# A change to a kernel

A Trainium2 kernel in raw Bass. Each change is traced through the code before it is run; then its result is given, and at the end why.

## The inputs

From the reference program:

~~~python
D_MODEL = 2048
BATCH = 1
SEQ = 512
DEPTH = 2
DEC_BATCH = 1
DEC_SEQ = 64
PAST_LEN = 512
CHUNK = 64
Q_BLOCK = 128
N_A_LAYERS = DEPTH // 2
N_B_LAYERS = DEPTH - N_A_LAYERS
FOX_HEADS = 16
FOX_HEAD_DIM = D_MODEL // FOX_HEADS
FOX_WIDTH = FOX_HEADS * FOX_HEAD_DIM
FOX_IN = 4 * FOX_WIDTH + FOX_HEADS
FOX_FORGET_BIAS = 3.0
MLA_HEADS = 16
Q_LORA_RANK = 512
KV_LORA_RANK = 512
QK_NOPE_DIM = 128
QK_ROPE_DIM = 64
V_HEAD_DIM = 128
MLA_WIDTH = MLA_HEADS * V_HEAD_DIM
MLA_IN = Q_LORA_RANK + MLA_WIDTH
MLA_SCALE = (QK_NOPE_DIM + QK_ROPE_DIM) ** -0.5
FOX_SCALE = FOX_HEAD_DIM ** -0.5
ROPE_THETA = 10000.0
NORM_EPS = 1e-6
NEG_INF = -1e30
kernel_name = 'yoco_fox_mla_streaming_encoder'
~~~

The reference program's inputs, by name, type and shape:

~~~text
x_prompt: float32 [1, 512, 2048]
x_sample: float32 [1, 64, 2048]
cache_fox_k: float32 [1, 1, 512, 16, 128]
cache_fox_v: float32 [1, 1, 512, 16, 128]
cache_fox_logf: float32 [1, 1, 512, 16]
cache_mla_ckv: float32 [1, 512, 512]
cache_mla_krope: float32 [1, 512, 64]
fox_norm_g: float32 [1, 2048]
fox_w_in: float32 [1, 2048, 8208]
fox_b_f: float32 [1, 16]
fox_q_norm_g: float32 [1, 128]
fox_k_norm_g: float32 [1, 128]
fox_w_out: float32 [1, 2048, 2048]
kv_norm_g: float32 [2048]
mla_w_dkv: float32 [2048, 576]
mla_ckv_norm_g: float32 [512]
mla_krope_norm_g: float32 [64]
mla_w_ukv: float32 [512, 16, 256]
mla_knope_norm_g: float32 [128]
mla_norm_g: float32 [1, 2048]
mla_w_in: float32 [1, 2048, 2560]
mla_qa_norm_g: float32 [1, 512]
mla_w_uq: float32 [1, 512, 16, 192]
mla_qnope_norm_g: float32 [1, 128]
mla_qrope_norm_g: float32 [1, 64]
mla_w_out: float32 [1, 2048, 2048]
~~~

## The kernel

This version passes the check below. Parts that the changes do not touch are left out, as marked.

~~~python
from contextlib import ExitStack
import numpy as np
import concourse.bass as bass
from concourse import mybir
F32 = mybir.dt.float32
F32R = mybir.dt.float32r
BF16 = mybir.dt.bfloat16
ALU = mybir.AluOpType
ACT = mybir.ActivationFunctionType
AX = mybir.AxisListType
P = 128
D_MODEL, SEQ, NEW, PAST = 2048, 512, 64, 512
# ... lines 13 to 21 left out
NT = SEQ // P
TT = NT + 1
SM = NT
KT = D_MODEL // P
LT = LAT // P
UK = 2
# ... lines 28 to 32 left out
    def __init__(self, sem, per=1, unit=1, credit=0, ahead=0):
        self.sem, self.per, self.unit, self.credit, self.ahead = sem, per, unit, credit, ahead
    def grant(self, eng):
        eng.sem_inc(self.sem, self.credit * self.unit)
    def wait(self, eng, step, k):
        v = (step * self.per + k + self.credit + self.ahead) * self.unit
        if not isinstance(v, int) or v > 0:
            eng.wait_ge(self.sem, v)
# ... lines 41 to 53 left out
class Core:
    def __init__(self, nc, ctx, dram):
# ... lines 56 to 61 left out
        self.bank = [ctx.enter_context(nc.psum_tensor(f"bank{b}", [P, 512], F32)) for b in range(8)]
        self.used = []
# ... lines 64 to 75 left out
    def sem(self, name, per=1, unit=1, credit=0, ahead=0):
        handle = self.nc.alloc_semaphore(name)
        self.used.append(handle)
# ... lines 79 to 88 left out
class Gemm:
    def __init__(self, c, tag, src, steps_, units, kk, n, raw, act, gain, place, slots=2, wplace=None):
        self.slots = slots
        self.c, self.src, self.steps, self.units, self.kk, self.n, self.raws = c, src, steps_, units, kk, n, raw
        self.hi, self.lo, self.smp = act
        self.gain = gain
        assert units % raw == 0 or raw >= units * steps_
        self.raw = [place(f"{tag}_raw{i}", [P, kk, n]) for i in range(raw)]
        place = wplace or place
        self.whi = [place(f"{tag}_whi{i}", [P, kk, n], F32R) for i in range(slots)]
        self.wlo = [place(f"{tag}_wlo{i}", [P, kk, n], F32R) for i in range(slots)]
        self.arrived = [c.sem(f"{tag}_arrived{i}", units // raw, 16) for i in range(raw)]
        self.w_hi = c.sem(f"{tag}_w_hi", units)
        self.w_lo = c.sem(f"{tag}_w_lo", units)
        self.used = c.sem(f"{tag}_used", units)
        self.done = c.sem(f"{tag}_done", NT)
    def load(self, eng, h, u):
        self.w_lo.wait(eng, h, u - self.raws + 1)
        eng.dma_start(self.raw[u % self.raws][:], self.src[h, u]).then_inc(self.arrived[u % self.raws].sem, 16)
    def make_hi(self, eng, h, u):
        self.arrived[u % self.raws].wait(eng, h, u // self.raws + 1)
        self.used.wait(eng, h, u - self.slots + 1)
        raw, hi = self.raw[u % self.raws], self.whi[u % self.slots]
        if self.gain is None:
            op = eng.activation(hi[:], raw[:], ACT.Copy)
        else:
            for k in range(self.kk):
                K = u * self.kk + k
                op = eng.activation(hi[:, k, :], raw[:, k, :], ACT.Copy, scale=self.gain[:, K:K + 1])
        op.then_inc(self.w_hi.sem, 1)
    def make_lo(self, eng, h, u):
        self.w_hi.wait(eng, h, u + 1)
        raw, hi, lo = self.raw[u % self.raws], self.whi[u % self.slots], self.wlo[u % self.slots]
        hi32 = hi[:].bitcast(F32)
        if self.gain is None:
            op = eng.tensor_tensor(lo[:], raw[:], hi32, ALU.subtract)
        else:
            for k in range(self.kk):
                K = u * self.kk + k
                op = eng.scalar_tensor_tensor(lo[:, k, :], raw[:, k, :], self.gain[:, K:K + 1], hi32[:, k, :],
                                              ALU.mult, ALU.subtract)
        op.then_inc(self.w_lo.sem, 1)
    def multiply(self, eng, h, u, t):
        out = self.c.bank[t][:, 0:self.n]
        whi, wlo = self.whi[u % self.slots], self.wlo[u % self.slots]
        first, last = u == 0, u == self.units - 1
        for k in range(self.kk):
            K = u * self.kk + k
            if t < SM:
                a_hi, a_lo = self.hi[:, K, t * P:(t + 1) * P], self.lo[:, K, t * P:(t + 1) * P]
                pairs = [(a_hi, whi), (a_hi, wlo), (a_lo, whi)]
            else:
                pairs = [(self.smp[:, K, :], whi), (self.smp[:, K, :], wlo)]
            for i, (a, w) in enumerate(pairs):
                op = eng.matmul(out, a, w[:, k, :], start=(first and k == 0 and i == 0),
                                stop=(last and k == self.kk - 1 and i == len(pairs) - 1))
        if t == SM:
            op.then_inc(self.used.sem, 1)
        elif last:
            op.then_inc(self.done.sem, 1)
def three(hi_a, lo_a, hi_b, lo_b):
    return [(hi_a, hi_b), (hi_a, lo_b), (lo_a, hi_b)]
class Transposer:
    def __init__(self, c, tag, src, act, ident, kt, banks=(0, 1, 2, 3), smp_banks=(4, 5), order=None):
        self.banks, self.smp_banks, self.order = banks, smp_banks, order
        self.c, self.src, self.ident, self.kt = c, src, ident, kt
        self.hi, self.lo, self.smp = act
# ... lines 156 to 171 left out
    def views(self, b, ks, s):
        if not s:
            k = ks[0]
            return self.c.bank[b][:, :], self.hi[:, k, :], self.lo[:, k, :]
        src = self.c.bank[b][:, 0:4 * NEW].rearrange("p (k t) -> p k t", k=4)
        return src, self.smp[:, ks[0]:ks[0] + 4, 0:NEW], self.smp[:, ks[0]:ks[0] + 4, NEW:2 * NEW]
    def pe(self, eng, part=slice(None)):
# ... lines 179 to 190 left out
    def act(self, eng, part=slice(None)):
        for i, b, ks, s, _ in self.jobs()[part]:
            src, hi, lo = self.views(b, ks, s)
            eng.wait_ge(self.turned.sem, i + 1)
            eng.activation(hi, src, ACT.Copy).then_inc(self.hi_out.sem, 1)
    def dve(self, eng, part=slice(None)):
        for i, b, ks, s, _ in self.jobs()[part]:
            src, hi, lo = self.views(b, ks, s)
            eng.wait_ge(self.hi_out.sem, i + 1)
            eng.tensor_tensor(lo, src, hi.bitcast(F32), ALU.subtract).then_inc(self.lo_out.sem, 1)
class Front:
    AHEAD = {0: (1,), 6: (2, 3), 11: (4, 5), 16: (6, 7)}
    FORGET = {0: (0,), 1: (1,), 2: (2, 3), 3: (4, 5), 4: (6, 7)}
    UNITS = KT // UK
    def __init__(self, c, K, H, free_at):
        self.c, self.K = c, K
        self.hi, self.lo, self.smp = K.act
        self.xt = [c.at(f"a_xt{u}", [P, UK, SEQ + NEW], F32, c.Y + u * 4608) for u in range(self.UNITS)]
# ... lines 209 to 213 left out
        self.sq = [place(f"a_sq{i}", [P, UK, SEQ + NEW]) for i in range(2)]
        self.acc, self.sum = place("a_acc", [P, UK, SEQ + NEW]), place("a_sum", [P, SEQ + NEW])
        self.wf, self.wfs = place("a_wf", [P, KT, HEADS]), place("a_wfs", [P, KT, 48], F32R)
        self.rb = place("a_rb", [P, TT, HEADS])
        assert place.cur[0] <= H.scratch_end
        place = c.packer(free_at)
        self.lf = place("a_lf", [HEADS, TIME])
        self.ss, self.half = place("a_ss", [P, TT]), place("a_half", [P, TT])
# ... lines 222 to 227 stand in the diff
        self.zero, self.decay_out = s("a_zero"), s("a_decay_out")
        self.f_mm, self.f_mv, self.f_sum = s("a_f_mm"), s("a_f_mv"), s("a_f_sum")
        self.ss_mm, self.ss_out, self.root, self.rows = s("a_ss_mm"), s("a_ss_out"), s("a_root"), s("a_rows")
        self.row_mm, self.scaled = s("a_row_mm"), s("a_scaled")
# ... lines 232 to 239 stand in the diff
            if u == 1:
                sp.dma_start(self.wf[:], d["w_f"]).then_inc(self.wf_in.sem, 16)
        sp.dma_start(K.ident[:], d["ident"]).then_inc(self.consts.sem, 16)
        for dst, name in K.loads:
# ... lines 244 to 253 left out
    def pool(self, pool):
        pool.memset(self.ss[:], 1.0).then_inc(self.zero.sem, 1)
        pool.memset(self.half[:], -0.5).then_inc(self.zero.sem, 1)
        pool.memset(self.wfs[:].bitcast(F32), 0.0).then_inc(self.zero.sem, 1)
        pool.wait_ge(self.added.sem, self.UNITS - 1)
        pool.wait_ge(self.zero.sem, 3)
# ... lines 260 to 265 stand in the diff
        act_.activation(self.hi[:, k, :], self.xt[u][:, :, 0:SEQ], ACT.Copy)
        act_.activation(self.smp[:, k, 0:NEW], self.xt[u][:, :, SEQ:], ACT.Copy).then_inc(self.x_hi.sem, 1)
    def act_square(self, act_, u):
        if u >= 2:
            act_.wait_ge(self.added.sem, max(u - 2, 1))
        act_.activation(self.sq[u % 2][:], self.xt[u][:], ACT.Square).then_inc(self.squared.sem, 1)
# ... lines 272 to 279 left out
        act_.activation(self.fbs[:, 0, :], b[6][0:HEADS, NEW:2 * NEW], ACT.Copy).then_inc(self.f_mv.sem, 1)
        act_.activation(self.fbs[:, 1, :], b[6][32:32 + HEADS, 0:NEW], ACT.Copy).then_inc(self.f_mv.sem, 1)
        act_.activation(self.fbs[:, 2, :], b[6][32:32 + HEADS, NEW:2 * NEW], ACT.Copy).then_inc(self.f_mv.sem, 1)
    def act_soft(self, act_):
        act_.wait_ge(self.f_sum.sem, 6)
# ... lines 285 to 290 stand in the diff
        dve.tensor_tensor(self.lo[:, k, :], self.xt[u][:, :, 0:SEQ], self.hi[:, k, :].bitcast(F32), ALU.subtract)
        dve.tensor_tensor(self.smp[:, k, NEW:2 * NEW], self.xt[u][:, :, SEQ:], self.smp[:, k, 0:NEW].bitcast(F32),
                          ALU.subtract).then_inc(self.x_lo.sem, 1)
    def dve_add(self, dve, u):
        dve.wait_ge(self.squared.sem, u + 1)
# ... lines 296 to 300 left out
        if u == self.UNITS - 1:
            dve.wait_ge(self.added.sem, u)
            dve.tensor_tensor(self.sum[:], self.acc[:, 0, :], self.acc[:, 1, :], ALU.add).then_inc(self.added.sem, 1)
    def dve_forget_weights(self, dve):
        gain = self.K.g_fox[:].rearrange("p (k o) -> p k o", o=1).broadcast_to([P, KT, HEADS])
        dve.wait_ge(self.wf_in.sem, 16)
        dve.tensor_tensor(self.wf[:], self.wf[:], gain, ALU.mult).then_inc(self.wf_g.sem, 1)
        dve.wait_ge(self.wf_hi.sem, 1)
        dve.tensor_tensor(self.wfs[:, :, 32:48], self.wf[:], self.wfs[:, :, 0:HEADS].bitcast(F32),
                          ALU.subtract).then_inc(self.wf_lo.sem, 1)
# ... lines 311 to 340 left out
    def dve_scan(self, dve):
        z, e, lf, F, one = self.z, self.e, self.lf, self.F, self.one
        dve.wait_ge(self.soft.sem, 2)
        dve.scalar_tensor_tensor(lf[:, 0:SEQ], z[:, 0:SEQ], 0.0, e[:, 0:SEQ], ALU.min, ALU.subtract).then_inc(self.logs.sem, 1)
        dve.scalar_tensor_tensor(lf[:, SEQ + PAST:], z[:, SEQ:], 0.0, e[:, SEQ:], ALU.min, ALU.subtract).then_inc(self.logs.sem, 1)
        dve.wait_ge(self.logs.sem, 2)
        dve.wait_ge(self.zero.sem, 4)
        dve.tensor_tensor_scan(F[:, 0:SEQ], one[:, 0:SEQ], lf[:, 0:SEQ], 0.0, ALU.mult, ALU.add).then_inc(self.scan.sem, 1)
# ... lines 349 to 354 stand in the diff
        pe.wait_ge(self.wf_lo.sem, 1)
        for k in range(u * UK, (u + 1) * UK):
            for i, a in enumerate((self.hi, self.lo)):
                op = pe.matmul(b[5][0:48, :], self.wfs[:, k, :], a[:, k, :], start=(k == 0 and i == 0),
                               stop=(k == KT - 1 and i == 1))
        if u == self.UNITS - 1:
            op.then_inc(self.f_mm.sem, 1)
        for k in range(u * UK, (u + 1) * UK):
            op = pe.matmul(b[6][0:48, 0:2 * NEW], self.wfs[:, k, :], self.smp[:, k, :], start=(k == 0), stop=(k == KT - 1))
        if u == self.UNITS - 1:
            op.then_inc(self.f_mm.sem, 1)
    def pe_sums(self, pe):
        pe.wait_ge(self.added.sem, self.UNITS)
        pe.wait_ge(self.gain_in.sem, 17)
        for t in range(TT):
            n = rows(t)
            op = pe.matmul(self.c.bank[7][0:n, t:t + 1], self.sum[:, t * P:t * P + n], self.K.one_col[:, :],
                           start=True, stop=True)
        op.then_inc(self.ss_mm.sem, 1)
    def pe_rows(self, pe):
        I = self.K.ident
        pe.wait_ge(self.rows.sem, 1)
# ... lines 377 to 382 left out
class Consts:
    def __init__(self, c):
# ... lines 385 to 392 left out
        self.one_col = place("one_col", [P, 1])
# ... lines 394 to 401 left out
        self.act = (c.at("x_hi", [P, KT, SEQ], F32R, c.X), c.at("x_lo", [P, KT, SEQ], F32R, c.X + 32768),
                    c.at("x_smp", [P, KT, 2 * NEW], F32R, c.X + 65536))
class FoxHead:
# ... lines 405 to 409 left out
    def __init__(self, c, K, place):
        self.c, self.K = c, K
        self.jobs = {n: (s, i) for i, (n, s) in enumerate(zip(self.NAMES, self.SLOTS))}
        self.slots = {False: dict(zip(self.NAMES, self.SLOTS)), True: dict(zip(self.NAMES, self.LAST))}
        self.raw = place("b_raw", [P, TT, 4, HD])
# ... lines 415 to 429 left out
        self.pt = [(place(f"b_pt{j}hi", [P, SEQ - f], F32R), place(f"b_pt{j}lo", [P, SEQ - f], F32R))
# ... lines 431 to 433 left out
        self.on = place("b_on", [NEW, HD])
# ... lines 435 to 485 left out
    def split_views(self, name):
# ... lines 487 to 498 left out
        if name[0] == "p":
            j = int(name[1])
            hi, lo = self.pt[j]
            a = j * P - self.first[j]
            return [(b[:, j * P:], hi[:, a:], lo[:, a:])]
        raise KeyError(name)
    def act_split(self, eng, g, name):
# ... lines 506 to 510 left out
        for src, hi, lo in self.split_views(name):
            op = eng.activation(hi, src, ACT.Copy)
        op.then_inc(self.hi_done.sem, 1)
    def dve_split(self, eng, g, name):
        self.hi_done.wait(eng, g, self.SPLITS.index(name) + 1)
        if name == "cache_k":
            eng.tensor_tensor(self.nklo[:, 0:PAST], self.ck[:], self.nkhi[:, 0:PAST].bitcast(F32),
                              ALU.subtract).then_inc(self.ck_lo.sem, 1)
            return
        for src, hi, lo in self.split_views(name):
            op = eng.tensor_tensor(lo, src, hi.bitcast(F32), ALU.subtract)
        self.release(op, name)
    def act_take(self, eng, h, t, gemm):
        if t < SM:
            gemm.done.wait(eng, h, t + 1)
            eng.activation(self.raw[:, t, :, :], self.c.bank[t][:, :].rearrange("p (s d) -> p s d", s=4),
                           ACT.Copy, scale=self.K.rstd0[:, t:t + 1]).then_inc(self.took.sem, 1)
        else:
            gemm.used.wait(eng, h, gemm.units)
# ... lines 530 to 534 left out
        raw = self.raw[0:NEW, SM, :, :].rearrange("p s d -> p (s d)")
# ... lines 536 to 538 left out
    def act_squares(self, eng, g):
        self.took_smp.wait(eng, g, 1)
        self.took.wait(eng, g, NT)
        for n, t in ((P, slice(0, NT)), (NEW, slice(SM, TT))):
            op = eng.activation(self.qk2[0:n, t, :, :], self.raw[0:n, t, 0:2, :], ACT.Square)
        op.then_inc(self.sq.sem, 1)
    def act_values(self, eng, g):
        for n, t in ((P, slice(0, NT)), (NEW, slice(SM, TT))):
# ... lines 547 to 550 left out
    def act_tanh(self, eng, g):
        for n, t in ((P, slice(0, NT)), (NEW, slice(SM, TT))):
            op = eng.activation(self.gate[0:n, t, :], self.raw[0:n, t, 3, :], ACT.Tanh, scale=0.5)
        op.then_inc(self.tanh.sem, 1)
    def act_exp(self, eng, g, name):
        b = self.bank(name)
        if name in ("sa", "sb"):
            i = ("sa", "sb").index(name)
            self.negmax.wait(eng, g, TT)
            op = eng.activation(self.pn[:, i * 288:(i + 1) * 288], b[0:NEW, 0:288], ACT.Exp, bias=self.nm[0:NEW, SM:TT],
                                scale=-1.0, accum_out=self.r2[:, i:i + 1])
        else:
            i = int(name[1])
            self.negmax.wait(eng, g, NT - i)
            op = eng.activation(self.p[i][:], b[:, 0:(i + 1) * P], ACT.Exp, bias=self.nm[:, i:i + 1],
                                scale=-1.0, accum_out=self.rs[:, i:i + 1])
# ... lines 567 to 577 left out
        src = self.bank("on")[NEW:2 * NEW, 0:256].rearrange("p (a d) -> p a d", a=2)
# ... lines 579 to 582 left out
    def dve_sums(self, eng, g):
        self.sq.wait(eng, g, 1)
        for n, t in ((P, slice(0, NT)), (NEW, slice(SM, TT))):
# ... lines 586 to 590 left out
    def dve_norm(self, eng, g):
        self.rst.wait(eng, g, 1)
        for t in range(TT):
            for s, gain in ((0, self.K.gq), (1, self.K.gk)):
                x = self.raw[0:rows(t), t, s, :]
                op = eng.scalar_tensor_tensor(x, x, self.rstd[0:rows(t), 2 * t + s:2 * t + s + 1], gain[0:rows(t), :],
                                              ALU.mult, ALU.mult)
        op.then_inc(self.normed.sem, 1)
    def dve_values(self, eng, g):
        self.v_hi.wait(eng, g, 1)
        for n, t in ((P, slice(0, NT)), (NEW, slice(SM, TT))):
            op = eng.tensor_tensor(self.v[0:n, t, 1, :], self.raw[0:n, t, 2, :], self.v[0:n, t, 0, :].bitcast(F32),
                                   ALU.subtract)
# ... lines 604 to 611 left out
    def dve_max(self, eng, g, name):
# ... lines 613 to 618 left out
        if name in ("sa", "sb"):
            i = ("sa", "sb").index(name)
            x, lo = b[0:NEW, 0:288], self.sn_lo[:, i * 288:(i + 1) * 288]
            self.sn_moved.wait(eng, g, i + 1)
            eng.tensor_tensor(lo, lo, self.decay_new[:, i * 288:(i + 1) * 288], ALU.add).then_inc(self.sn_added.sem, 1)
# ... lines 624 to 652 left out
        src = self.bank("on")[0:NEW, 0:256].rearrange("p (a d) -> p a d", a=2)
        self.release(eng.tensor_tensor(self.on_sum[:], src, self.on_lo[:], ALU.add), "on")
# ... lines 655 to 658 left out
    def pe_job(self, eng, g, name):
        K, b = self.K, self.bank(name)
# ... lines 661 to 665 left out
        elif name in ("q", "k"):
            for t in range(NT):
                op = eng.transpose(b[:, t * P:(t + 1) * P], self.raw[:, t, "qk".index(name), :], K.ident[:, :])
        elif name in ("s0", "s1", "s2", "s3"):
# ... lines 670 to 673 left out
            q = slice(i * P, (i + 1) * P)
            for m, (x, y) in enumerate(three(self.qhi, self.qlo, self.khi, self.klo)):
                op = eng.matmul(b[:, 0:n], x[:, q], y[:, 0:n], start=(m == 0), stop=(m == 2))
        elif name in ("sa", "sb"):
            i = ("sa", "sb").index(name)
            k = slice(i * 288, (i + 1) * 288)
# ... lines 680 to 693 left out
        elif name == "o":
# ... lines 695 to 697 left out
            for j in range(NT):
                f = self.first[j]
                for m, (x, y) in enumerate(three(self.v[:, j, 0, :], self.v[:, j, 1, :], *self.pt[j])):
# ... lines 701 to 716 left out
def block_b(c, K, proj):
# ... lines 718 to 720 left out
    G = Gemm(c, "b", d["w_fox"], HEADS, KT // UK, UK, 512, RAW_FOX, act, K.g_fox, place)
    H = FoxHead(c, K, place)
    A = Front(c, K, H, place.cur[0])
# ... lines 724 to 727 left out
    with nc.Block() as block:
        @block.sync
        def _(sp):
            def body(h, last, g):
# ... lines 732 to 745 left out
                if h is not None:
# ... lines 747 to 753 left out
                    else:
                        A.sp_end(sp)
# ... lines 756 to 760 left out
                    if g is None:
                        A.sp_logf(sp)
            A.sp_start(sp, G)
# ... lines 764 to 767 left out
            for u in range(proj.G.raws):
                G.w_lo.wait(sp, HEADS - 1, U - proj.G.raws + u + 1)
# ... lines 770 to 776 left out
            sp.wait_ge(A.out.sem, 32)
        @block.gpsimd
        def _(pool):
# ... lines 780 to 784 left out
            A.pool(pool)
            pool.wait_ge(A.consts.sem, A.n_const)
# ... lines 787 to 803 left out
        def _(act_):
            def body(h, last, g):
                for s in range(5 * U):
                    if g is None:
                        for u in A.AHEAD.get(s, ()):
                            A.act_x(act_, u)
                    if h is not None and (s == 0 or (s > 5 and s % 5 == 1)) and not (last and s // 5 == U - 1):
                        n = s // 5 + 1
                        G.make_hi(act_, h + n // U if n >= U else h, n % U)
                    if g is None:
                        if s == 0:
                            A.act_square(act_, 0)
                        for u in A.AHEAD.get(s, ()):
                            A.act_square(act_, u)
                        if s == 0:
                            A.act_forget_weights(act_)
                        if s == 26:
                            A.act_logits(act_)
                            A.act_soft(act_)
                        if s == 31:
                            act_.activation(H.warm[:], K.one_col[:], ACT.Tanh)
                    if h is not None and last and s == 5 * (U - 1):
                        G.used.wait(act_, h, U - 1)
# ... lines 827 to 829 left out
                    if h is None and s == 5 * (U - 2) + 1:
                        proj.G.make_hi(act_, 0, U - 1)
                    if g is not None:
# ... lines 833 to 841 left out
                        for name, slot in H.slots[h is None].items():
                            if slot + 1 == s:
# ... lines 844 to 862 left out
                                if name == "ont" and h is None:
                                    H.wait_out_of(act_, g, name)
                                    proj.split_new_hi(act_, U - 1)
                                    proj.G.make_hi(act_, 1, 0)
                    if h is not None and s >= 5 * (U - 1) + 1:
                        t = s - 5 * (U - 1) - 1
                        if t == 0 and g is None:
                            act_.wait_ge(A.root.sem, 1)
                        if t == 0 and g is not None:
                            H.v_lo.wait(act_, g, 1)
                            H.gated.wait(act_, g, 1)
                            H.out.wait(act_, g, 4)
# ... lines 875 to 883 stand in the diff
                body(h, False, h - 1)
            body(HEADS - 1, True, HEADS - 2)
            H.wait_out_of(act_, HEADS - 2, "ont")
            body(None, True, HEADS - 1)
        @block.vector
        def _(dve):
            for bank_free in H.free:
                bank_free.grant(dve)
            dve.memset(K.one_col[:], 1.0).then_inc(A.gain_in.sem, 1)
            def body(h, last, g):
                for s in range(5 * U):
                    if g is None:
                        for u in A.AHEAD.get(s, ()):
                            A.dve_x(dve, u)
                        if s == 26:
                            A.dve_mean_squares(dve)
                    if h is not None and (s == 0 or (s > 5 and s % 5 == 1)) and not (last and s // 5 == U - 1):
                        n = s // 5 + 1
                        G.make_lo(dve, h + n // U if n >= U else h, n % U)
                    if g is None:
                        for u in A.AHEAD.get(s, ()):
                            A.dve_add(dve, u)
                        if s == 0:
                            A.dve_forget_weights(dve)
                        if s == 26:
                            A.dve_rows(dve)
                            A.dve_logits(dve)
                            A.dve_soft(dve)
                        if s == 31:
                            A.dve_scan(dve)
# ... lines 914 to 917 left out
                    if h is None and s == 5 * (U - 2) + 1:
                        proj.G.make_lo(dve, 0, U - 1)
                    if g is not None:
# ... lines 921 to 931 left out
                        for name, slot in H.slots[h is None].items():
                            if slot + 1 == s:
# ... lines 934 to 945 left out
                                elif name == "ont" and h is None:
                                    proj.split_new_lo(dve, U - 1)
                                    proj.G.make_lo(dve, 1, 0)
                        if s == H.slots[h is None]["sb"] + 3:
# ... lines 950 to 958 stand in the diff
                body(h, False, h - 1)
            body(HEADS - 1, True, HEADS - 2)
            body(None, True, HEADS - 1)
        @block.tensor
        def _(pe):
            def body(h, last, g):
# ... lines 965 to 980 stand in the diff
                            if u == 4:
                                A.pe_sums(pe)
                        if g is None and (u, t) == (5, 2):
                            A.pe_rows(pe)
                    else:
# ... lines 986 to 990 left out
                        proj.multiply(pe, u, t)
# ... lines 992 to 1001 left out
class OutProj:
    def __init__(self, c, K, tag, w, o, act, resid, base, finish, raw, lead, gplace=None, fplace=None):
# ... lines 1004 to 1006 left out
        self.G = Gemm(c, tag, w, D_MODEL // 512, KT // UK, UK, 512, raw, act, None, gplace or place)
# ... lines 1008 to 1017 left out
    def split_hi(self, act_, u):
        hi, _, smp = self.act
        k = slice(u * UK, (u + 1) * UK)
        act_.activation(hi[:, k, :], self.o[:, k, 0:SEQ], ACT.Copy)
        act_.activation(smp[:, k, 0:NEW], self.o[:, k, SEQ:SEQ + NEW], ACT.Copy).then_inc(self.hi_o.sem, 1)
        self.G.make_hi(act_, 0, u)
    def split_rows_hi(self, act_, u):
        k = slice(u * UK, (u + 1) * UK)
        act_.activation(self.act[0][:, k, :], self.o[:, k, 0:SEQ], ACT.Copy).then_inc(self.hi_o.sem, 1)
    def split_new_hi(self, act_, u):
        k = slice(u * UK, (u + 1) * UK)
        act_.activation(self.act[2][:, k, 0:NEW], self.o[:, k, SEQ:SEQ + NEW], ACT.Copy).then_inc(self.hi_o.sem, 1)
    def split_rows_lo(self, dve, u):
        hi, lo, _ = self.act
        k = slice(u * UK, (u + 1) * UK)
        dve.wait_ge(self.hi_o.sem, u + 1)
        dve.tensor_tensor(lo[:, k, :], self.o[:, k, 0:SEQ], hi[:, k, :].bitcast(F32), ALU.subtract).then_inc(self.lo_o.sem, 1)
    def split_new_lo(self, dve, u):
        smp = self.act[2]
        k = slice(u * UK, (u + 1) * UK)
        dve.wait_ge(self.hi_o.sem, u + 2)
        dve.tensor_tensor(smp[:, k, NEW:2 * NEW], self.o[:, k, SEQ:SEQ + NEW], smp[:, k, 0:NEW].bitcast(F32),
                          ALU.subtract).then_inc(self.lo_o.sem, 1)
    def split_o_lo(self, eng, u):
        hi, lo, smp = self.act
        k = slice(u * UK, (u + 1) * UK)
        eng.wait_ge(self.hi_o.sem, u + 1)
        eng.tensor_tensor(lo[:, k, :], self.o[:, k, 0:SEQ], hi[:, k, :].bitcast(F32), ALU.subtract)
        eng.tensor_tensor(smp[:, k, NEW:2 * NEW], self.o[:, k, SEQ:SEQ + NEW], smp[:, k, 0:NEW].bitcast(F32),
                          ALU.subtract).then_inc(self.lo_o.sem, 1)
    def split_lo(self, dve, u):
        hi, lo, smp = self.act
        k = slice(u * UK, (u + 1) * UK)
        dve.wait_ge(self.hi_o.sem, u + 1)
        dve.tensor_tensor(lo[:, k, :], self.o[:, k, 0:SEQ], hi[:, k, :].bitcast(F32), ALU.subtract)
        dve.tensor_tensor(smp[:, k, NEW:2 * NEW], self.o[:, k, SEQ:SEQ + NEW], smp[:, k, 0:NEW].bitcast(F32),
                          ALU.subtract).then_inc(self.lo_o.sem, 1)
        self.G.make_lo(dve, 0, u)
    def multiply(self, pe, u, t):
        if t == 0:
            self.G.w_lo.wait(pe, 0, u + 1)
            pe.wait_ge(self.lo_o.sem, u + 1)
        if t == SM and self.lead and u == self.G.units - 1:
            pe.wait_ge(self.lo_o.sem, u + 2)
        self.G.multiply(pe, 0, u, t)
# ... lines 1063 to 1065 left out
    def load_res(self, sp, n):
        if n >= 2:
            self.rows_out.wait(sp, n - 2, TT)
        for q, t in ((P, slice(0, NT)), (NEW, slice(SM, TT))):
            sp.dma_start(self.res[n % 2][0:q, t, :],
                         self.resid[0:q, t, n * 512:(n + 1) * 512]).then_inc(self.res_in[n % 2].sem, 16)
    def block(self):
        c, G, F, res, tmp = self.c, self.G, self.finish, self.res, self.tmp
# ... lines 1074 to 1076 left out
        with c.nc.Block() as block:
# ... lines 1078 to 1105 left out
            def _(act_):
                for n in range(N):
                    for u in left[n]:
                        if n == 0:
                            self.split_hi(act_, u)
                        elif u:
                            G.make_hi(act_, n, u)
# ... lines 1113 to 1116 left out
                    if n + 1 < N:
                        if left[n]:
                            G.make_hi(act_, n + 1, 0)
                    elif self.ahead:
                        self.ahead.make_hi(act_, 0, 0)
                    G.used.wait(act_, n, U)
# ... lines 1123 to 1127 left out
            def _(dve):
                for n in range(N):
                    for u in left[n]:
                        if n == 0:
                            self.split_lo(dve, u)
                        elif u:
                            G.make_lo(dve, n, u)
                        if n == N - 1 and u:
                            F.dve_unit(dve, u - 1)
                    if n + 1 < N:
                        if left[n]:
                            G.make_lo(dve, n + 1, 0)
                    elif self.ahead:
                        self.ahead.make_lo(dve, 0, 0)
# ... lines 1142 to 1154 left out
            def _(pe):
                for n in range(N):
                    for u in left[n]:
                        for t in self.tiles(n, u):
                            if n == 0:
                                self.multiply(pe, u, t)
                                continue
                            if t == self.tiles(n, u)[0]:
                                G.w_lo.wait(pe, n, u + 1)
                            if u == 0:
                                rows_out.wait(pe, n - 1, t + 1)
                            G.multiply(pe, n, u, t)
# ... lines 1167 to 1169 left out
class FinishC:
    def __init__(self, c, K, tag, place, rows_out):
        self.c, self.K, self.rows_out = c, K, rows_out
# ... lines 1173 to 1182 left out
    def sp_step(self, sp, n):
        self.rows_out.wait(sp, n, TT)
        for q, t in ((P, slice(0, NT)), (NEW, slice(SM, TT))):
# ... lines 1186 to 1193 left out
        K = self.K
# ... lines 1195 to 1238 left out
    def pe_tail(self, pe, ahead):
        for u in range(self.EARLY):
            ahead.w_lo.wait(pe, 0, u + 1)
# ... lines 1242 to 1306 left out
def block_de(c, K, S, fin, Gd, Gf):
# ... lines 1308 to 1320 left out
    raw = place("d_raw", [P, TT, LAT + ROPE])
# ... lines 1322 to 1329 left out
    M = 2 * TT
# ... lines 1331 to 1414 left out
    with nc.Block() as block:
        @block.sync
        def _(sp):
# ... lines 1418 to 1424 left out
            for G, n in seq:
                for u in left(G, n):
# ... lines 1427 to 1447 left out
                    if (G, n, u) == (Ge, 6, 0):
                        Gm.w_lo.wait(sp, 4, U)
# ... lines 1450 to 1457 left out
        def _(pool):
# ... lines 1459 to 1481 left out
            for i, (t, a) in enumerate(((S.cos, 0), (S.sin, H2), (S.cos, H2), (S.sin, 0))):
                gain = S.gqr[:, a:a + H2].rearrange("p (o d) -> p o d", o=1).broadcast_to([P, M, H2])
                pool.tensor_tensor(flat(tab[:, i, :, :, :]), flat(t[:]), gain, ALU.mult).then_inc(e_init.sem, 1)
# ... lines 1485 to 1490 left out
        def _(act_):
            def take(G, n):
                if G is Ge:
# ... lines 1494 to 1502 left out
                    G.used.wait(act_, n, G.units)
                    act_.activation(x[0:NEW, :, SM, :], c.bank[SM][NEW:2 * NEW, 0:2 * BR].rearrange("p (h d) -> p h d", h=2),
                                    ACT.Copy).then_inc(e_took_lo.sem, 1)
                elif G is Gd or n == 0:
# ... lines 1507 to 1511 left out
                    for t in range(NT):
                        G.done.wait(act_, n, t + 1)
                        act_.activation(raw[:, t, a:a + w], c.bank[t][:, 0:w], ACT.Copy,
                                        scale=K.rstd1[:, t:t + 1]).then_inc(took.sem, 1)
                    G.used.wait(act_, n, U)
                    act_.activation(raw[0:NEW, SM, a:a + w], c.bank[SM][NEW:2 * NEW, 0:w], ACT.Copy).then_inc(took_lo.sem, 1)
                else:
# ... lines 1519 to 1521 left out
                    for t in range(NT):
                        G.done.wait(act_, n, t + 1)
                        act_.activation(gate[:, t, :], c.bank[t][:, :], ACT.Tanh,
                                        scale=K.half_rstd1[:, t:t + 1]).then_inc(th.sem, 1)
                    G.used.wait(act_, n, U)
# ... lines 1527 to 1530 left out
                    act_.activation(gate[0:NEW, SM, :], lat_lo[:], ACT.Tanh,
                                    scale=K.half_rstd1[0:NEW, SM:TT]).then_inc(th.sem, 1)
            for j, (G, n) in enumerate(seq):
                for u in left(G, n):
# ... lines 1535 to 1559 left out
                    if (G, n, u) == (Ge, 7, 3):
                        act_.wait_ge(pc_in.sem, 16)
                        Gm.used.wait(act_, 4, U)
# ... lines 1563 to 1569 left out
        def _(dve):
# ... lines 1571 to 1596 left out
            for j, (G, n) in enumerate(seq):
                for u in left(G, n):
# ... lines 1599 to 1623 left out
                    if (G, n, u) == (Gm, 0, 4):
                        dve.wait_ge(init.sem, 3)
                        dve.wait_ge(past_hi.sem, 1)
                        dve.tensor_tensor(S.kr[1][0:ROPE, SEQ:SEQ + PAST], pkr[:], S.kr[0][0:ROPE, SEQ:SEQ + PAST].bitcast(F32),
                                          ALU.subtract).then_inc(past_lo.sem, 1)
                    if (G, n) == (Gm, 0) and u in halves:
                        Tc.dve(dve, halves[u])
                    if G is Gm and (n, u) in kr_at:
                        i, cols, src = kr_at[n, u]
                        dve.wait_ge(kr_hi.sem, i)
                        dve.tensor_tensor(S.kr[1][0:ROPE, cols], src, S.kr[0][0:ROPE, cols].bitcast(F32),
                                          ALU.subtract).then_inc(kr_lo.sem, 1)
# ... lines 1636 to 1643 left out
                    if (G, n, u) == (Ge, 7, 3):
                        dve.wait_ge(past_hi.sem, 2)
                        dve.tensor_tensor(S.pc[1][:], pc[:], S.pc[0][:].bitcast(F32), ALU.subtract).then_inc(past_lo.sem, 1)
# ... lines 1647 to 1654 left out
        def _(pe):
            for j, (G, n) in enumerate(seq):
                last, m = seq[j - 1] if j else (None, 0)
                for u in left(G, n):
                    G.w_lo.wait(pe, n, u + 1)
# ... lines 1660 to 1696 left out
class MlaHead:
# ... lines 1698 to 1708 left out
        self.c, self.K, self.S = c, K, S
        self.G = G
# ... lines 1711 to 1720 left out
        self.on = place("f_on", [NEW, HD])
# ... lines 1722 to 1794 left out
    def split_views(self, name):
# ... lines 1796 to 1799 left out
        if name in full:
            hi, lo = full[name]
# ... lines 1802 to 1813 left out
        hi, lo = self.pt[j]
        a = j * P - self.first[j]
        return [(b[:, j * P:], hi[:, a:], lo[:, a:])]
    def pe_tile(self, eng, h, tau, par):
        S, G = self.S, self.G
        whi, wlo = G.whi[par], G.wlo[par]
        bank = self.c.bank[tau // 2]
        if tau == 0:
            G.w_lo.wait(eng, h, 1)
# ... lines 1823 to 1825 left out
        for k in range(LT):
            if tau < 2 * NT:
                hi, lo = (S.c[0], S.c[1]) if tau < NT else S.pc
# ... lines 1829 to 1839 left out
        K, S, b, v = self.K, self.S, self.bank(name), self.v_own[par]
# ... lines 1841 to 1845 left out
        I = K.ident
# ... lines 1847 to 1856 left out
        elif name in ("kp", "ka"):
# ... lines 1858 to 1860 left out
        elif name in ("s0", "s1", "s2", "s3"):
# ... lines 1862 to 1868 left out
        elif name in ("sa", "sb"):
# ... lines 1870 to 1913 left out
        elif name in self.SPLITS:
# ... lines 1915 to 1930 left out
    def act_exp(self, eng, g, name):
        b = self.bank(name)
        if name in ("sa", "sb"):
            i = ("sa", "sb").index(name)
            self.negmax.wait(eng, g, TT)
            op = eng.activation(self.pn[:, i * 288:(i + 1) * 288], b[0:NEW, 0:288], ACT.Exp, bias=self.nm[0:NEW, SM:TT],
                                scale=-1.0, accum_out=self.r2[:, i:i + 1])
# ... lines 1938 to 1956 left out
    def act_weights(self, eng, h, par):
        G = self.G
        G.arrived[0].wait(eng, h, 1)
        if not isinstance(h, int) or h > 1:
            G.done.wait(eng, h - 2, NT)
        eng.activation(G.whi[par][:], G.raw[0][:], ACT.Copy).then_inc(G.w_hi.sem, 1)
    def dve_weights(self, eng, h, par):
        G = self.G
        G.w_hi.wait(eng, h, 1)
        eng.tensor_tensor(G.wlo[par][:], G.raw[0][:], G.whi[par][:].bitcast(F32), ALU.subtract).then_inc(G.w_lo.sem, 1)
# ... lines 1967 to 1970 left out
        src = self.c.bank[b][:, :].rearrange("p (t n) -> p t n", t=2)[:, :, HD:]
        return src, v[:, t:t + 2, 0, :], v[:, t:t + 2, 1, :]
    def act_values(self, eng, h, b, par):
        src, hi, _ = self.value_views(b, par)
# ... lines 1975 to 1983 left out
        elif name in ("sa", "sb"):
# ... lines 1985 to 2039 left out
    def dve_values(self, eng, h, b, par):
        self.v_hi.wait(eng, h, b + 1)
        src, hi, lo = self.value_views(b, par)
        eng.tensor_tensor(lo, src, hi.bitcast(F32), ALU.subtract).then_inc(self.v_lo.sem, 1)
def block_f(c, K, S, G, tail):
# ... lines 2045 to 2058 left out
    with nc.Block() as block:
        @block.sync
        def _(sp):
# ... lines 2062 to 2083 left out
            G.w_lo.wait(sp, HEADS - 1, 1)
# ... lines 2085 to 2259 left out
def program(nc, dram):
    with ExitStack() as ctx:
        c = Core(nc, ctx, dram)
        K = Consts(c)
        proj = OutProj(c, K, "c", dram["w_out1"], K.o_fox, K.act, dram["x"], c.W, FinishC, raw=RAW_FOX, lead=KT // UK)
        c.used = []
        block_b(c, K, proj)
        c.old = c.used
        S = Shared(c)
# ... lines 2269 to 2273 left out
        Gf.used = Gf.done
# ... lines 2275 to 2280 left out
def lay_out(a):
# ... lines 2282 to 2300 left out
    xt = np.concatenate([g["x_prompt"][0], g["x_sample"][0]]).T
# ... lines 2302 to 2357 left out
~~~

## The check

Each version is built for the chip and then run in the instruction-level simulator with its race detector on. The run must end, and the outputs must be finite and agree with the reference within bounds. A version can fail by a data race, a semaphore race, a deadlock, NaN or inf, wrong values, a read of memory that it has not written, or a refusal by the build. The simulator fills memory that was never written with NaN and refuses most reads of bytes that still belong to an earlier tile. The race detector takes semaphore waits and drains, with what follows from them, as order. Queue order serves between TensorE's matmuls and transposes, except in the row-tile case below; on another engine it does not order a compute instruction's write after an earlier compute instruction's read, whatever the distance. It also counts as data races, when nothing orders them, two engines on one PSUM bank and 32-partition quadrant, reads included; two matmuls from different row tiles of one tiling mode into one bank and quadrant; and two Pool instructions in which different Q7 cores both read or both write the same 16 partitions, the cores being counted from each operand's start partition. A wait on an engine's compute instruction covers its earlier compute instructions. Most reads of SBUF or PSUM bytes last written under another tensor's name are refused, padding included.

## Change 1, to the kernel above

~~~diff
--- before.py
+++ after.py
@@ -222,6 +222,7 @@
         assert place.cur[0] <= K.base, (place.cur[0], K.base)
         s = c.sem
         self.gain_in, self.consts = s("a_gain_in"), s("a_consts")
+        self.first_x, self.first_w, self.first_hi, self.first_lo = (s(f"a_first_{n}") for n in ("x", "w", "hi", "lo"))
         self.x_in = [s(f"a_x_in{u}") for u in range(self.UNITS)]
         self.x_hi, self.x_lo, self.squared, self.added = s("a_x_hi"), s("a_x_lo"), s("a_squared"), s("a_added")
         self.wf_in, self.wf_g, self.wf_hi, self.wf_lo = s("a_wf_in"), s("a_wf_g"), s("a_wf_hi"), s("a_wf_lo")
@@ -232,8 +233,12 @@
         self.soft, self.logs, self.scan, self.f_neg, self.out = (s(f"a_{n}") for n in ("soft", "logs", "scan", "f_neg", "out"))
     def sp_start(self, sp, G):
         K, d = self.K, self.c.dram
+        sp.dma_start(self.xt[0][:, 0, :], d["xt"][0][:, 0, :]).then_inc(self.first_x.sem, 16)
+        sp.dma_start(G.raw[0][:, 0, :], G.src[0, 0][:, 0, :]).then_inc(self.first_w.sem, 16)
         sp.dma_start(K.g_fox[:], d["g_fox"]).then_inc(self.gain_in.sem, 16)
-        for u in range(self.UNITS):
+        sp.dma_start(self.xt[0][:, 1, :], d["xt"][0][:, 1, :]).then_inc(self.x_in[0].sem, 16)
+        sp.dma_start(G.raw[0][:, 1, :], G.src[0, 0][:, 1, :]).then_inc(G.arrived[0].sem, 16)
+        for u in range(1, self.UNITS):
             sp.dma_start(self.xt[u][:], d["xt"][u]).then_inc(self.x_in[u].sem, 16)
             if u < G.raws:
                 G.load(sp, 0, u)
@@ -260,6 +265,17 @@
         pool.memset(self.one[:], 1.0).then_inc(self.zero.sem, 1)
         pool.wait_ge(self.ss_out.sem, 2)
         pool.tensor_tensor(self.K.rstd0[:], self.ss[:], self.half[:], ALU.pow).then_inc(self.root.sem, 1)
+    def act_first(self, act_, G):
+        act_.wait_ge(self.first_x.sem, 16)
+        act_.activation(self.hi[:, 0, :], self.xt[0][:, 0, 0:SEQ], ACT.Copy).then_inc(self.first_hi.sem, 1)
+        act_.wait_ge(self.first_w.sem, 16)
+        act_.wait_ge(self.gain_in.sem, 16)
+        act_.activation(G.whi[0][:, 0, :], G.raw[0][:, 0, :], ACT.Copy, scale=G.gain[:, 0:1]).then_inc(self.first_hi.sem, 1)
+        act_.wait_ge(self.x_in[0].sem, 16)
+        act_.activation(self.hi[:, 1, :], self.xt[0][:, 1, 0:SEQ], ACT.Copy)
+        act_.activation(self.smp[:, 0:UK, 0:NEW], self.xt[0][:, :, SEQ:], ACT.Copy).then_inc(self.x_hi.sem, 1)
+        G.arrived[0].wait(act_, 0, 1)
+        act_.activation(G.whi[0][:, 1, :], G.raw[0][:, 1, :], ACT.Copy, scale=G.gain[:, 1:2]).then_inc(G.w_hi.sem, 1)
     def act_x(self, act_, u):
         k = slice(u * UK, (u + 1) * UK)
         act_.wait_ge(self.x_in[u].sem, 16)
@@ -285,6 +301,20 @@
         act_.activation(self.e[:], self.e[:], ACT.Exp).then_inc(self.soft.sem, 1)
         act_.wait_ge(self.soft.sem, 1)
         act_.activation(self.e[:], self.e[:], ACT.Ln, bias=self.K.one_col[0:HEADS, :]).then_inc(self.soft.sem, 1)
+    def dve_first(self, dve, G):
+        x, hi32, whi32 = self.xt[0], self.hi[:].bitcast(F32), G.whi[0][:].bitcast(F32)
+        dve.wait_ge(self.first_hi.sem, 1)
+        dve.tensor_tensor(self.lo[:, 0, :], x[:, 0, 0:SEQ], hi32[:, 0, :], ALU.subtract)
+        dve.wait_ge(self.first_hi.sem, 2)
+        dve.scalar_tensor_tensor(G.wlo[0][:, 0, :], G.raw[0][:, 0, :], G.gain[:, 0:1], whi32[:, 0, :], ALU.mult,
+                                 ALU.subtract).then_inc(self.first_lo.sem, 1)
+        dve.wait_ge(self.x_hi.sem, 1)
+        dve.tensor_tensor(self.lo[:, 1, :], x[:, 1, 0:SEQ], hi32[:, 1, :], ALU.subtract)
+        dve.tensor_tensor(self.smp[:, 0:UK, NEW:2 * NEW], x[:, :, SEQ:], self.smp[:, 0:UK, 0:NEW].bitcast(F32),
+                          ALU.subtract).then_inc(self.x_lo.sem, 1)
+        G.w_hi.wait(dve, 0, 1)
+        dve.scalar_tensor_tensor(G.wlo[0][:, 1, :], G.raw[0][:, 1, :], G.gain[:, 1:2], whi32[:, 1, :], ALU.mult,
+                                 ALU.subtract).then_inc(G.w_lo.sem, 1)
     def dve_x(self, dve, u):
         k = slice(u * UK, (u + 1) * UK)
         dve.wait_ge(self.x_hi.sem, u + 1)
@@ -349,6 +379,25 @@
         dve.tensor_tensor_scan(F[:, SEQ:], one[:, SEQ:], lf[:, SEQ:], 0.0, ALU.mult, ALU.add).then_inc(self.scan.sem, 1)
         dve.wait_ge(self.scan.sem, 2)
         dve.tensor_scalar(self.nF[:], F[:], -1.0, None, ALU.mult).then_inc(self.f_neg.sem, 1)
+    def pe_first(self, pe, G):
+        b, whi, wlo = self.c.bank, G.whi[0], G.wlo[0]
+        tile = lambda t: slice(t * P, (t + 1) * P)
+        pe.wait_ge(self.first_hi.sem, 2)
+        for t in range(NT):
+            pe.matmul(b[t][:, :], self.hi[:, 0, tile(t)], whi[:, 0, :], start=True, stop=False)
+        pe.wait_ge(self.first_lo.sem, 1)
+        for t in range(NT):
+            pe.matmul(b[t][:, :], self.hi[:, 0, tile(t)], wlo[:, 0, :], start=False, stop=False)
+            pe.matmul(b[t][:, :], self.lo[:, 0, tile(t)], whi[:, 0, :], start=False, stop=False)
+        pe.wait_ge(self.x_lo.sem, 1)
+        G.w_lo.wait(pe, 0, 1)
+        for t in range(NT):
+            for x, w in three(self.hi[:, 1, tile(t)], self.lo[:, 1, tile(t)], whi[:, 1, :], wlo[:, 1, :]):
+                pe.matmul(b[t][:, :], x, w, start=False, stop=False)
+        for k in range(UK):
+            pe.matmul(b[SM][:, :], self.smp[:, k, :], whi[:, k, :], start=(k == 0), stop=False)
+            op = pe.matmul(b[SM][:, :], self.smp[:, k, :], wlo[:, k, :], start=False, stop=False)
+        op.then_inc(G.used.sem, 1)
     def pe_forget(self, pe, u):
         b = self.c.bank
         pe.wait_ge(self.x_lo.sem, u + 1)
@@ -875,9 +924,7 @@
                         H.act_take(act_, h, t, G)
                 if h is not None:
                     H.act_take(act_, h, SM, G)
-            A.act_x(act_, 0)
-            act_.wait_ge(A.gain_in.sem, 16)
-            G.make_hi(act_, 0, 0)
+            A.act_first(act_, G)
             body(0, False, None)
             act_.wait_ge(zero.sem, 8)
             with act_.Fori(1, HEADS - 1) as h:
@@ -950,9 +997,8 @@
                             H.dve_scale_gate(dve, g)
                 if h is not None:
                     H.dve_take(dve, h)
-            A.dve_x(dve, 0)
             dve.wait_ge(A.gain_in.sem, 17)
-            G.make_lo(dve, 0, 0)
+            A.dve_first(dve, G)
             body(0, False, None)
             dve.wait_ge(zero.sem, 8)
             with dve.Fori(1, HEADS - 1) as h:
@@ -965,16 +1011,19 @@
                 for s in range(5 * U):
                     u, t = s // 5, s % 5
                     if h is not None:
-                        if t == 0:
+                        if t == 0 and (g is not None or u):
                             G.w_lo.wait(pe, h, u + 1)
                         if u == 0 and g is not None:
                             if t < SM:
                                 H.took.wait(pe, g, t + 1)
                             else:
                                 H.took_smp.wait(pe, g, 1)
-                        if g is None and t == 0:
+                        if g is None and t == 0 and u:
                             pe.wait_ge(A.x_lo.sem, u + 1)
-                        G.multiply(pe, h, u, t)
+                        if g is not None or u:
+                            G.multiply(pe, h, u, t)
+                        elif t == 0:
+                            A.pe_first(pe, G)
                         if g is None and t == SM:
                             for v in A.FORGET.get(u, ()):
                                 A.pe_forget(pe, v)
~~~

### Trace

1. The hunks, in order.
 - Front.__init__: four new semaphores, `first_x`, `first_w`, `first_hi`, `first_lo`.
 - `sp_start`: the loads of `xt[0]` and `G.raw[0]` for unit 0 are split by k. The k=0 halves signal the new semaphores, and the k=1 halves signal `x_in[0]` and `arrived[0]`. The loop starts at u=1.
 - `act_first`: writes `hi[:,0]`, `whi[0][:,0]`, `hi[:,1]`, `smp[:,0:2,0:64]`, `whi[0][:,1]`.
 - `dve_first`: writes the matching `lo`, `wlo[0]` and `smp` columns 64:128.
 - `pe_first`: unit 0's matmuls into banks 0 to 4, and one `used` increment.
 - The act and vector preludes call the new functions in place of act_x/make_hi and dve_x/make_lo.
 - The PE body skips waits and `multiply` when g is None and u=0, and calls `pe_first` at t=0.

2. Semaphore creation. `s = c.sem`, and `sem` appends each handle to `self.used`, so the four join the set of the others in Front. The full count cannot be formed from the printed lines; the growth is four, against 256 in the core. Each object carries `.sem`, as the new waits use it.

3. Load counts. Does any later wait miss a completion? `first_x` gets 16, `first_w` 16, `x_in[0]` 16, `arrived[0]` 16. The old code gave `x_in[0]` 16 and `arrived[0]` 16 through `load(sp, 0, 0)`, whose `w_lo.wait` had value 0-raws+1 <= 0 and so emitted nothing. Later `arrived[0].wait(h, u // raws + 1)` for u=raws wants 32: 16 from unit 0 and 16 from the next load. The counts agree. The loop from u=1 still loads units 1 to raws-1 and still issues `wf` at u=1.
 The halves are disjoint: [P, 576] of `xt[0]` and [P, 512] of `raw[0]`, each with a matching DRAM slice. The Trainium skill ("DMA: Bandwidth & Descriptors") says that issue order on one queue does not order completion. Every reader must be tested for both.

4. ACT. `hi[:,0]` waits `first_x` 16. `whi[0][:,0]` waits `first_w` 16 and `gain_in` 16. `hi[:,1]` waits `x_in[0]` 16. The `smp` copy reads `xt[0][:, :, SEQ:]`, both halves, with both waits already passed on this engine. `whi[0][:,1]` waits `arrived[0].wait(act_, 0, 1)` = 16. `act_square(act_, 0)` reads all of `xt[0]` later on the same engine, so both halves are covered.
 `gain_in` also gets +1 from the vector memset: can the 1 make the 16 arrive before the gain? At the granularity of a whole completion, 1 alone is below 16 and only the DMA's 16 passes it. Partial DMA counts plus 1 could reach 16 on the chip, since the skill's page warns that only the full 16 means landed. The removed line was `act_.wait_ge(A.gain_in.sem, 16)` with the same two increments, so that exposure is the same in value and source as in the version that passes. It is not introduced here.

5. ACT increments. `first_hi` goes 1, 2; `x_hi` 1; `w_hi` 1. The old prelude gave `x_hi` 1 and `w_hi` 1. Then `act_x(1)` makes `x_hi` 2, which is what `dve_x(1)` wants (u+1), and `make_hi(0,1)` makes `w_hi` 2. These counts close.

6. DVE. It waits `gain_in` 17 first, so its gain reads are covered. `first_hi` 1 covers `hi[:,0]` and, through ACT's wait, the k=0 half of `xt[0]`. `first_hi` 2 covers `whi[0][:,0]` and `raw[0][:,0]`. `wlo[0][:,0]` then increments `first_lo`. `x_hi` 1 covers `hi[:,1]`, `smp` and both halves of x. `w_hi` 1 covers `whi[0][:,1]` and `raw[0][:,1]`. No DVE instruction reads another DVE result here, so the skill's warning on same-engine read-after-write ("VectorE: DVE Perf Modes") has nothing to catch. All operands start at partition 0 and lie in SBUF; shapes are [P,512] on all sides, and [P,2,64] for smp. Increments: `x_lo` 1, `w_lo` 1, as before.

7. Reuse of `raw[0]`. The next load into slot 0 is u=raws, waiting `w_lo` 1. That increment comes after all of DVE's reads and after DVE's wait on `w_hi` 1, which follows both ACT reads. The new early reads at k=0 precede these on each engine, so they are covered too.

8. PE, first trips. Wait `first_hi` 2; t=0: `hi[:,0,0:128]` by `whi[:,0]` into bank 0, start=True. The same goes for t=3, columns 384:512, bank 3. Inputs are ready by step 4. Wait `first_lo` 1: does it cover `lo[:,0]`, which has no increment? It was issued earlier on DVE, and a wait on an engine's compute instruction covers its earlier compute ones. It closes. Then `hi*wlo` and `lo*whi` for k=0 use start=False.
 Wait `x_lo` 1 and `w_lo` 1: k=1's `hi`, `lo`, `whi`, `wlo` and all of `smp` are then ordered, the ACT writes through DVE's waits on `x_hi` and `w_hi`. `three(...)` gives hi*hi, hi*lo, lo*hi, the pairs of `multiply`.

9. PSUM flags. Five groups, in banks 0 to 4, are open at once: does one start clear another? The skill's PSUM page limits the clearing to the bank written, and each t has its own bank. Within a bank there is exactly one start, on the first matmul, and every later one accumulates. Bank 4: start at k=0 with `whi`, False on the other three. Banks 0 to 3 receive 1+2+3 = 6 products, bank 4 receives 4, equal to the old trips at u=0. Units 1 to 7 go on through `multiply`, where `first` is False, and the stop comes at u=7.

10. PE counts. `used` gets one increment on the last bank-4 matmul, after all reads of `whi[0]`/`wlo[0]` in PE order. `make_hi(0,2)` waits 2-2+1 = 1 before overwriting slot 0: covered. `make_lo(0,2)` follows through `w_hi`. `done` is incremented only at u=7, by `multiply`, unchanged.
 Steps s=1..4 for g None do nothing except at t=4, where `pe_forget(0)` runs with its own `x_lo` and `wf_lo` waits. At u=1, t=0 both waits (w_lo 2, x_lo 2) are kept. For h >= 1, `g is not None` holds, so the `w_lo` wait and `multiply` stand at u=0, and the `took` waits are untouched. With h None the outer branch is as before.

11. Cycles. SP start waits on nothing for unit 0. ACT's prelude waits only on DMAs. DVE waits on ACT and on DMAs. PE waits on both. No engine in the prelude waits on PE, so no cycle forms.

12. Legality. Matmul operands are F32R on both sides, 128 by 128 stationary with 512 moving, into one F32 bank. `self.hi[:].bitcast(F32)` indexed afterwards has the form that `make_lo` uses for `hi32`. The ACT scale is a [P,1] column. DMA dtypes are F32 on the SBUF side, as in the whole loads that they replace.

13. Weighing. No fault was found. The riskiest new access is PE's read of `lo[:,0]` and `whi[0][:,0]` before the unit's normal signals. It is closed by `pe.wait_ge(self.first_hi.sem, 2)` and `pe.wait_ge(self.first_lo.sem, 1)`, the latter on the DVE instruction after the write of `lo[:,0]`. What remains is the unseen total of semaphores. The forecast is that the version passes.

Verdict before the run: it passes the check (chance of passing: 93 in 100).

### Result

The version failed with a semaphore race.

~~~text
SemaphoreRace: Activation (I-465) waits for semaphore $162 a_gain_in >= 16, which can be met by DVE (I-949) (incremented it to 1), SP (I-164) (incremented it to 17) and also by SP (I-164) (incremented it to 17): on hardware the wait may pass after either.
~~~

## Trying a fix

`a_gain_in` gets 1 from the DVE memset of `one_col` (I-949, to 1) and 16 from the SP load of `g_fox` (I-164, to 17). The wait of `act_first` for 16 (I-465) can be met by both, or by SP's 16 alone; the 1 is ordered neither after the wait nor after the 16. Step 4 saw the two sources but called the exposure unchanged. The old wait followed `act_x`, which waited for `x_in[0]`, loaded after `g_fox`; now `first_x` and `first_w` are loaded ahead of it. That reordering likely exposed the wait. A repair must make the wait count both increments: 17, as `dve.wait_ge(A.gain_in.sem, 17)` and `pe_sums` do. That keeps the new load order; no other printed wait asks 16 of it.

~~~diff
--- before.py
+++ after.py
@@ -270,5 +270,5 @@
         act_.activation(self.hi[:, 0, :], self.xt[0][:, 0, 0:SEQ], ACT.Copy).then_inc(self.first_hi.sem, 1)
         act_.wait_ge(self.first_w.sem, 16)
-        act_.wait_ge(self.gain_in.sem, 16)
+        act_.wait_ge(self.gain_in.sem, 17)
         act_.activation(G.whi[0][:, 0, :], G.raw[0][:, 0, :], ACT.Copy, scale=G.gain[:, 0:1]).then_inc(self.first_hi.sem, 1)
         act_.wait_ge(self.x_in[0].sem, 16)
~~~

The printed increments total 16 + 1 = 17, so a wait for 17 needs both and has no second way to pass. The new dependence is of ACT on the DVE memset, which stands before every DVE wait in the printed prelude, so no cycle forms. No count or space changes. The counts of `first_hi`, `first_lo`, `x_hi`, `w_hi` and `used` close; a second fault hidden by this one is the remaining risk, and a small one. Chance of passing: 92 in 100.

The patched version passed the check.

The run confirms that a wait for 17 removes the race and that no second fault shows in the simulator; the patched version was not run on a chip. The patch cures the fault and keeps the new load order. It gives up a little: ACT also waits for a memset whose result `act_first` does not read. "A repair must make the wait count both increments" is too strong: ordering the 1 after ACT's wait would do too.

## Why change 1 failed

An increment that a wait does not count is safe when it is ordered after the wait or after the increments that the wait counts; it races only when it is ordered after neither. Before the change the wait on `x_in[0]` stood first; the DMA page's strongly ordered semaphore writes let that later load cover `g_fox` if it runs on all 16 engines, as its 128 partitions suggest. The messages do not show whether the checker credits this. On a chip, 1 plus 15 partial increments could pass the wait, so the scaled activation could read gains not yet landed.

The trace in hindsight. Step 4 named both producers and the partial-count arithmetic, then dismissed them: "that exposure is the same in value and source as in the version that passes". Only the wait line was compared, not what preceded it. `sp.dma_start(K.g_fox[:], d["g_fox"])` moved behind two other loads, and the removed `A.act_x(act_, 0)` took away the `x_in[0]` wait that stood before the gain wait. In `act_first` the `x_in[0]` wait comes after the first use of the gain.

Step 4 is right that, counted in whole completions, only the DMA passes the wait. Step 13's "No fault was found" and its choice of `lo[:,0]` as part of the riskiest access follow from step 4's dismissal. The counts in steps 3, 5, 8, 9 and 10 hold.

To carry over. When a change reorders DMA issues or moves a wait earlier, recheck each semaphore that a DMA shares with another producer: a wait for 16 with an extra 1 in flight is safe only if something before it already covers the whole DMA, or if the 1 is ordered after the wait or after the DMA's increments.
